# A change to a kernel

A Trainium2 kernel in raw Bass. Each change is traced through the code before it is run; then its result is given, and at the end why.

## The inputs

From the reference program:

~~~python
D_MODEL = 1024
BATCH = 1
SEQ = 1024
DEPTH = 1
N_META = 16
BLOCK_Q = 128
HEAD_DIM = 64
N_HEADS_DIFF = 8
DIFF_V_DIM = 2 * HEAD_DIM
D_QK_DIFF = 2 * N_HEADS_DIFF * HEAD_DIM
D_DIFF = N_HEADS_DIFF * DIFF_V_DIM
N_HEADS_SB = 16
D_SB = N_HEADS_SB * HEAD_DIM
D_FF = 4 * D_MODEL
ROPE_THETA = 10000.0
EPS = 1e-6
IN_SIZES = [D_QK_DIFF, D_QK_DIFF, D_DIFF, D_SB, D_SB, D_SB, D_MODEL, D_MODEL]
D_IN = sum(IN_SIZES)
kernel_name = "hybrid_diffattn_stickbreaking_gated"
_drawn_inputs = setup_inputs
def setup_inputs(seed: int = 0) -> dict:
    key = jax.random.key(seed)
    ks = jax.random.split(key, 16)
    nrm = jax.random.normal
    f32 = jnp.float32
    return {
        "x": nrm(ks[0], (BATCH, SEQ, D_MODEL), f32),
        "meta_tokens": nrm(ks[1], (N_META, D_MODEL), f32),
        "norm_mix_g": 1.0 + 0.02 * nrm(ks[2], (DEPTH, D_MODEL), f32),
        "w_in": nrm(ks[3], (DEPTH, D_MODEL, D_IN), f32) * D_MODEL ** -0.5,
        "lambda_q1": 0.1 * nrm(ks[4], (DEPTH, HEAD_DIM), f32),
        "lambda_k1": 0.1 * nrm(ks[5], (DEPTH, HEAD_DIM), f32),
        "lambda_q2": 0.1 * nrm(ks[6], (DEPTH, HEAD_DIM), f32),
        "lambda_k2": 0.1 * nrm(ks[7], (DEPTH, HEAD_DIM), f32),
        "subln_g": 1.0 + 0.02 * nrm(ks[8], (DEPTH, DIFF_V_DIM), f32),
        "w_out_a": nrm(ks[9], (DEPTH, D_DIFF, D_MODEL), f32) * D_DIFF ** -0.5,
        "w_out_b": nrm(ks[10], (DEPTH, D_SB, D_MODEL), f32) * D_SB ** -0.5,
        "w_out": nrm(ks[11], (DEPTH, D_MODEL, D_MODEL), f32) * D_MODEL ** -0.5,
        "norm_mlp_g": 1.0 + 0.02 * nrm(ks[12], (DEPTH, D_MODEL), f32),
        "w_up": nrm(ks[13], (DEPTH, D_MODEL, D_FF), f32) * D_MODEL ** -0.5,
        "w_down": nrm(ks[14], (DEPTH, D_FF, D_MODEL), f32) * D_FF ** -0.5,
        "norm_final_g": 1.0 + 0.02 * nrm(ks[15], (D_MODEL,), f32),
    }
def setup_inputs(seed=0):
    import zlib
    import numpy as np
    out = dict(_drawn_inputs(seed))
    spreads = {}
    factors = {'norm_mix_g': 3.14,
     'lambda_k1': 4.285,
     'lambda_q2': 4.548,
     'subln_g': 18.262,
     'norm_mlp_g': 10.147,
     'norm_final_g': 22.929}
    for name, (base, spread) in spreads.items():
        noise = np.random.default_rng([zlib.crc32(name.encode()), seed]).standard_normal(out[name].shape)
        drawn = base * np.exp(spread * noise) if base else spread * noise
        out[name] = __import__('jax').numpy.asarray(drawn.astype(out[name].dtype))
    for name, factor in factors.items():
        out[name] = (out[name] * factor).astype(out[name].dtype)
    return out
~~~

## The kernel

This version passes the check below. Parts that the changes do not touch are left out, as marked.

~~~python
from contextlib import ExitStack
import math
import numpy as np
import concourse.bass as bass
from concourse import mybir
F32 = mybir.dt.float32
F32R = mybir.dt.float32r
ALU = mybir.AluOpType
ACT = mybir.ActivationFunctionType
AXX = mybir.AxisListType.X
P = 128
BANK = 512
D = 1024
KT = D // P
META = 16
SEQ = 1024
L = META + SEQ
HD = 64
UNITS = 8
# ... lines 20 to 30 left out
QT = SEQ // P
KEY_TILES = QT + 1
def words(ap):
    return ap.bitcast(F32)
class Scratch:
# ... lines 36 to 44 left out
    def sb(self, name, shape, dt=F32):
        return self.ctx.enter_context(self.nc.sbuf_tensor(name, shape, dt))
    def sem(self, name):
        self.used.append(self.nc.alloc_semaphore(name))
        return self.used[-1]
    def sems(self, name, n):
        return [self.sem(f"{name}{i}") for i in range(n)]
# ... lines 52 to 54 left out
        sq = s.sb("n_sq", [P, D])
# ... lines 56 to 59 left out
        g_loaded = s.sem("n_g_loaded")
# ... lines 61 to 63 left out
        turned, hi_done, lo_done = s.sem("n_turned"), s.sem("n_hi_done"), s.sem("n_lo_done")
# ... lines 65 to 125 left out
def product3(pe, bank, w_hi, w_lo, x_hi, x_lo, kts, first=True, last=True):
    for n, kt in enumerate(kts):
        pe.matmul(bank, w_lo(kt), x_hi(kt), start=(first and n == 0), stop=False)
        pe.matmul(bank, w_hi(kt), x_lo(kt), start=False, stop=False)
        mm = pe.matmul(bank, w_hi(kt), x_hi(kt), start=False, stop=(last and n == len(kts) - 1))
    return mm
def stage_channels(nc, ps, tag, w_in, cols, chunk_lists, hn_hi, hn_lo, rope, store, gate=None):
# ... lines 133 to 135 left out
    wv = w_in.rearrange("(k p) n -> p k n", p=P)
    with Scratch(nc) as s:
        w_raw = [s.sb(f"{tag}_w_raw{i}", [P, KT, P]) for i in range(2)]
        w_hi = [s.sb(f"{tag}_w_hi{i}", [P, KT, P], F32R) for i in range(2)]
        w_lo = [s.sb(f"{tag}_w_lo{i}", [P, KT, P], F32R) for i in range(2)]
# ... lines 141 to 147 left out
        w_loaded = s.sems(f"{tag}_w_loaded", 2)
        w_hi_done, w_lo_done = s.sems(f"{tag}_w_hi_done", 2), s.sems(f"{tag}_w_lo_done", 2)
        tables = s.sem(f"{tag}_tables")
        mm_done = s.sem(f"{tag}_mm_done")
        swapped, sin_done, cos_done, added = (s.sem(f"{tag}_swapped"), s.sem(f"{tag}_sin_done"),
                                              s.sem(f"{tag}_cos_done"), s.sem(f"{tag}_added"))
        hi_done, lo_done = s.sem(f"{tag}_hi_done"), s.sem(f"{tag}_lo_done")
# ... lines 155 to 166 left out
                def body(u, last):
                    for w in range(2):
                        if not last:
                            sp.wait_ge(w_lo_done[w], u + 1)
                            load(u + 1, w)
                    for c, (w, t0, n) in enumerate(chunks):
                        if gate:
                            sp.wait_ge(hi_done, u * C + (c + 1))
                            for dst, p0, m in store(u, w, 0, t0, n):
                                sp.dma_start(dst, words(o_hi[p0:p0 + m, c, 0:n])).then_inc(hi_stored[c], 16)
                        else:
                            sp.wait_ge(lo_done, u * C + (c + 1))
                            for dst, p0, m in store(u, w, 0, t0, n):
                                sp.dma_start(dst, words(o_hi[p0:p0 + m, c, 0:n])).then_inc(hi_stored[c], 16)
                            for dst, p0, m in store(u, w, 1, t0, n):
                                sp.dma_start(dst, words(o_lo[p0:p0 + m, c, 0:n])).then_inc(lo_stored[c], 16)
# ... lines 183 to 213 left out
                def body(u, last):
                    split(u, 1)
                    for c in range(C + 1):
                        if rope and c < C:
                            swap(u, c)
                        if c == first_of[1] and not last:
                            split(u + 1, 0)
                        if rope and c >= 1:
                            high(u, c - 1)
                        if not rope and c < C:
                            high(u, c)
# ... lines 225 to 235 left out
                def body(u):
                    for c, (w, t0, n) in enumerate(chunks):
                        pool.wait_ge(swapped, u * C + (c + 1))
                        pool.tensor_tensor(rot2[:, c, 0:n], swp[:, c, 0:n], sin[:, t0:t0 + n],
                                           ALU.mult).then_inc(sin_done, 1)
# ... lines 241 to 256 left out
                def add(u, c):
                    w, t0, n = chunks[c]
                    dve.wait_ge(sin_done, u * C + (c + 1))
                    dve.wait_ge(cos_done, u * C + (c + 1))
                    dve.tensor_tensor(rot[:, c, 0:n], rot[:, c, 0:n], rot2[:, c, 0:n], ALU.add).then_inc(added, 1)
# ... lines 262 to 267 left out
                def body(u, last):
                    split(u, 1)
                    for c in range(C + 2):
                        if rope and c < C:
                            times_cos(u, c)
                        if c == first_of[1] and not last:
                            split(u + 1, 0)
                        if rope and 1 <= c <= C:
                            add(u, c - 1)
                        if rope and c >= 2:
                            low(u, c - 2)
                        if not rope and not gate and c < C:
                            low(u, c)
# ... lines 281 to 293 left out
                def body(u, first):
                    for c, (w, t0, n) in enumerate(chunks):
                        if c in first_of:
                            pe.wait_ge(w_lo_done[w], u + 1)
                        if not first:
                            pe.wait_ge(bank_free, u * C - C + c + 1)
                        mm = product3(pe, ps[c][:, 0:n],
                                      lambda k: w_hi[w][:, k, :], lambda k: w_lo[w][:, k, :],
                                      lambda k: hn_hi[:, k, t0:t0 + n], lambda k: hn_lo[:, k, t0:t0 + n], range(KT))
                        mm.then_inc(mm_done, 1)
# ... lines 304 to 306 left out
def stage_values(nc, ps, w_in, hn_hi, hn_lo, v_dram):
    T = QT + 1
# ... lines 309 to 311 left out
        w_raw = s.sb("v_w_raw", [P, KT, BANK])
        w_hi, w_lo = s.sb("v_w_hi", [P, KT, BANK], F32R), s.sb("v_w_lo", [P, KT, BANK], F32R)
        out = s.sb("v_out", [P, T, UPG, 2 * P], F32R)
        w_loaded = s.sem("v_w_loaded")
        w_hi_done, w_lo_done = s.sem("v_w_hi_done"), s.sem("v_w_lo_done")
        mm_done, hi_done, lo_done = s.sem("v_mm_done"), s.sem("v_hi_done"), s.sem("v_lo_done")
        stored = s.sems("v_stored", T)
        wv = w_in.rearrange("(k p) n -> p k n", p=P)
# ... lines 320 to 423 left out
    half = len(chunks) // 2
# ... lines 425 to 455 left out
def stage_diff(nc, ps, q_dram, k_dram, v_dram, o_dram, lams, subln_g, ident, ident_r, mask_r):
    EXP_LAG, MIX_LAG, LAG = 1, 2, 4
    S_BANKS, T_BANKS, PV_BANK, SUM_BANK = ps[0:4], ps[4:6], ps[6], ps[7]
    with Scratch(nc) as s:
# ... lines 460 to 479 left out
        small_loaded, prep = s.sem("d_small_loaded"), s.sem("d_prep")
# ... lines 481 to 507 left out
        with nc.Block() as block:
# ... lines 509 to 776 left out
            def _(pool):
                pool.wait_ge(lam_ready, 6)
                pool.partition_broadcast(neg_lam[:, :], lam_s[0:1, 5:6]).then_inc(lam_spread, 1)
                with pool.Fori(0, UNITS) as u:
                    for i in range(QT):
                        w = META + P * (i + 1)
# ... lines 783 to 789 stand in the diff
    GPU = 2 * GPH
    with Scratch(nc) as s:
# ... lines 792 to 796 left out
        at_lo = s.sb("s_at_lo", [P, 2, KEY_TILES, 2 * P], F32R)
# ... lines 798 to 804 stand in the diff
        pv_done, o_low_done, o_summed = s.sem("s_pv_done"), s.sem("s_o_low_done"), s.sem("s_o_summed")
        o_hi_done, o_lo_done = s.sem("s_o_hi_done"), s.sem("s_o_lo_done")
        o_stored = s.sems("s_o_stored", 4)
# ... lines 808 to 814 left out
        def run(eng, unit, flush):
            unit(0, 0, 0, True)
            unit(0, 1, 1, False)
            with eng.Fori(1, UNITS // 2) as v:
# ... lines 819 to 821 left out
        with nc.Block() as block:
            @block.sync
            def _(sp):
# ... lines 825 to 830 stand in the diff
                        for x, src in enumerate((o_hi, o_lo)):
                            sp.dma_start(o_dram[x, bass.ds(u * P, P), q * 2 * P:(q + 1) * 2 * P],
                                         words(src[:, q, :])).then_inc(o_stored[q], 16)
                with sp.Fori(0, UNITS // 2 - 1) as v:
                    for p in range(2):
                        sp.wait_ge(pv_done, (v * 2 + (p + 1)) * 8 + 2)
                        ub.load(sp, v * 2 + (p + 2), p, q_dram, k_dram, v_dram, UNITS)
                        stores(v * 2 + p)
                for p in range(2):
# ... lines 840 to 845 stand in the diff
                    i, h = n_item // 2, n_item % 2
# ... lines 847 to 850 left out
                    last = c == len(score_chunks(i)) - 1
# ... lines 852 to 1025 left out
def stage_constants(nc, ident, ident_r, causal_r, strict_r):
    with Scratch(nc) as s:
        masks = s.sb("c_masks", [P, 2, P])
        zeroed, selected, done = s.sem("c_zeroed"), s.sem("c_selected"), s.sem("c_done")
        with nc.Block() as block:
# ... lines 1031 to 1042 left out
            def _(dve):
                dve.wait_ge(selected, 3)
                dve.tensor_copy(ident_r[:, :], ident[:, :]).then_inc(done, 1)
# ... lines 1046 to 1180 stand in the diff
            def _(sp):
# ... lines 1182 to 1192 stand in the diff
                with sp.Fori(0, TP - 1) as v:
                    for p in range(2):
                        sp.wait_ge(mm_done, (v * 2 + p) * 2 + 2)
                        load_m(v * 2 + (p + 2), p)
            @block.scalar
            def _(act):
                def square(t, p):
                    act.wait_ge(added, t * 2 + 2)
                    act.activation(sq[:, :], h2[:, bass.ds(t, 1), :].rearrange("p o c -> p (o c)"), ACT.Square,
# ... lines 1202 to 1204 left out
                def high(t):
                    for k in range(KT):
                        if k % 4 == 0:
# ... lines 1208 to 1218 stand in the diff
                    square(v * 2 + 1, 1)
                    high(v * 2)
                    square(v * 2 + 2, 0)
                    high(v * 2 + 1)
                square(QT - 1, 1)
                high(QT - 2)
# ... lines 1225 to 1231 stand in the diff
                        dve.tensor_tensor(dst, ps[half][:, :], dst, ALU.add).then_inc(added, 1)
                def scale(t, p):
                    dve.wait_ge(squared, t + 1)
                    dve.tensor_scalar(ssum[:, p:p + 1], ssum[:, p:p + 1], 1.0 / D, EPS, ALU.mult, ALU.add).then_inc(mean_eps, 1)
# ... lines 1236 to 1238 left out
                    dve.tensor_scalar(y[:, p, :], h2[:, bass.ds(t, 1), :].rearrange("p o c -> p (o c)"),
                                      rstd[:, p:p + 1], None, ALU.mult).then_inc(scaled, 1)
                def low(t):
                    for k in range(KT):
                        if k % 4 == 0:
                            dve.wait_ge(hi_done, t * KT + (k + 4))
                        dve.scalar_tensor_tensor(out=hm_lo[:, k, bass.ds(t * P, P)],
# ... lines 1246 to 1268 stand in the diff
            @block.tensor
            def _(pe):
# ... lines 1271 to 1283 stand in the diff
                        pe.wait_ge(lo_done, t * KT)
                    for k in range(KT):
                        mm = pe.transpose(ps[4 + k // 4][:, (k % 4) * P:(k % 4 + 1) * P], y[:, p, k * P:(k + 1) * P],
                                          ident[:, :])
# ... lines 1288 to 1292 left out
                with pe.Fori(1, TP) as v:
                    product(v, v * 2, 0, False)
                    turn(v * 2 - 1, 1)
# ... lines 1296 to 1303 stand in the diff
        u_raw = [s.sb(f"f_u_raw{i}", [P, KT, P]) for i in range(2)]
# ... lines 1305 to 1315 stand in the diff
        up_done, relued, sqd, r_hi_done, r_lo_done = (s.sem("f_up_done"), s.sem("f_relued"), s.sem("f_sqd"),
                                                      s.sem("f_r_hi_done"), s.sem("f_r_lo_done"))
        down_done, added = s.sem("f_down_done"), s.sem("f_added")
        uv = w_up.rearrange("o (k p) n -> p (o k) n", p=P)
        dv = w_down.rearrange("o (g k p) n -> (o g) p k n", p=P, k=FT)
        UC = FT * CH
        DC = QT * 2
        with nc.Block() as block:
            @block.sync
            def _(sp):
                def load_u(g, f):
                    sp.dma_start(u_raw[f % 2][:, :, :], uv[:, :, bass.ds((g * FT + f) * P, P)]).then_inc(u_loaded[f % 2], 16)
                def body(g, last):
                    for f in range(FT):
                        if f < FT - 2 or not last:
                            sp.wait_ge(u_lo_done, g * FT + (f + 1))
                            load_u(g + 1 if f >= FT - 2 else g, (f + 2) % FT)
                        if f == 0:
                            sp.wait_ge(d_lo_done, g * 2 + 2)
                            sp.dma_start(d_raw[:, :, :], dv[g, :, :, 0:BANK]).then_inc(d_loaded, 16)
                        if f == 2:
                            sp.wait_ge(d_lo_done, g * 2 + 3)
                            sp.dma_start(d_raw[:, :, :], dv[g, :, :, BANK:D]).then_inc(d_loaded, 16)
# ... lines 1339 to 1344 left out
            def _(act):
# ... lines 1346 to 1349 left out
                def split_d(g, half):
                    act.wait_ge(d_loaded, (g * 2 + (half + 1)) * 16)
                    act.wait_ge(down_done, (g + 1) * DC)
                    act.activation(d_hi[half][:, :, :], d_raw[:, :, :], ACT.Copy).then_inc(d_hi_done, 1)
# ... lines 1354 to 1356 left out
                    act.activation(relu[:, n % 2, :], ps[n % 4][:, :], ACT.Relu).then_inc(relued, 1)
# ... lines 1358 to 1364 stand in the diff
                def body(g):
                    split_u(g, 0)
                    split_u(g, 1)
                    for n in range(UC):
                        rectify(g, n)
                        high(g, n)
                        if n in (1, 3):
                            split_u(g, n // 2 + 2)
                        if n in (2, 5):
                            split_d(g, n // 3)
# ... lines 1375 to 1377 left out
            def _(dve):
# ... lines 1379 to 1382 left out
                def split_d(g, half):
                    dve.wait_ge(d_hi_done, g * 2 + (half + 1))
                    dve.tensor_tensor(d_lo[half][:, :, :], d_raw[:, :, :], d_hi[half][:, :, :],
                                      ALU.subtract).then_inc(d_lo_done, 1)
                def square(g, n):
                    dve.wait_ge(relued, g * UC + (n + 1))
                    dve.scalar_tensor_tensor(out=sq[:, n % 2, :], in0=ps[n % 4][:, :], scalar=0.0,
                                             in1=relu[:, n % 2, :], op0=ALU.max, op1=ALU.mult).then_inc(sqd, 1)
# ... lines 1391 to 1398 stand in the diff
                    dst = h2[:, t, half * BANK:(half + 1) * BANK]
                    dve.tensor_tensor(dst, ps[4 + n % 4][:, :], dst, ALU.add).then_inc(added, 1)
                dve.sem_inc(added, 4)
                dve.sem_inc(d_lo_done, 2)
                with dve.Fori(0, GROUPS) as g:
# ... lines 1404 to 1415 left out
            def _(pe):
                def body(g, first):
                    for n in range(UC):
# ... lines 1419 to 1423 left out
                        product3(pe, ps[n % 4][:, :], lambda k: u_hi[f % 2][:, k, :], lambda k: u_lo[f % 2][:, k, :],
                                 lambda k: hm_hi[:, k, c * BANK:(c + 1) * BANK],
                                 lambda k: hm_lo[:, k, c * BANK:(c + 1) * BANK], range(KT)).then_inc(up_done, 1)
                    for n in range(DC):
# ... lines 1428 to 1430 left out
                        pe.wait_ge(added, g * DC + (n + 1))
# ... lines 1432 to 1438 stand in the diff
                            mm = pe.matmul(o, x(r_hi), d_hi[half][:, k, :], start=False, stop=(k == FT - 1))
                        mm.then_inc(down_done, 1)
                body(0, True)
                with pe.Fori(1, GROUPS) as g:
                    body(g, False)
def stage_final(nc, final_g, h2, out):
    with Scratch(nc) as s:
        g = s.sb("z_g", [P, D])
        sq = s.sb("z_sq", [P, 2, D])
        ssum, rstd = s.sb("z_ssum", [P, QT]), s.sb("z_rstd", [P, QT])
        g_loaded, squared, normed, stored = s.sem("z_g_loaded"), s.sem("z_squared"), s.sem("z_normed"), s.sem("z_stored")
# ... lines 1450 to 1478 left out
def layer(nc, a, cos, sin, out):
    with ExitStack() as keep:
        def sb(name, shape, dt=F32):
            return keep.enter_context(nc.sbuf_tensor(name, shape, dt))
        ps = [keep.enter_context(nc.psum_tensor(f"bank{i}", [P, BANK], F32)) for i in range(8)]
        ident, ident_r = sb("ident", [P, P]), sb("ident_r", [P, P], F32R)
        causal_r, strict_r = sb("causal_r", [P, P], F32R), sb("strict_r", [P, P], F32R)
        q_dram = [nc.dram_tensor(f"q_scratch{b}", (UNITS, 2, 2, HD, SEQ), F32).ap() for b in range(2)]
        k_dram = [nc.dram_tensor(f"k_scratch{b}", (UNITS, 2, 2, HD, L), F32).ap() for b in range(2)]
        v_dram = nc.dram_tensor("v_scratch", (2 * UNITS, L, 2 * P), F32).ap()
        o_dram = [nc.dram_tensor(f"o_scratch{b}", (2, D, SEQ), F32).ap() for b in range(2)]
        m_dram = nc.dram_tensor("m_scratch", (2, D, SEQ), F32).ap()
        gate_dram = nc.dram_tensor("gate_scratch", (2, D, SEQ), F32).ap()
        w_in = a["w_in"].rearrange("o k n -> (o k) n")
        stage_constants(nc, ident, ident_r, causal_r, strict_r)
        with Scratch(nc) as s:
# ... lines 1495 to 1508 left out
            stage_channels(nc, ps, "pg", w_in, (GA_COL, GB_COL), (Q_CHUNKS, Q_CHUNKS), hn_hi, hn_lo,
                           None, place_gate, gate=True)
            stage_values(nc, ps, w_in, hn_hi, hn_lo, v_dram)
# ... lines 1512 to 1524 stand in the diff
def rope_tables():
# ... lines 1526 to 1529 left out
def kernel(**inputs):
# ... lines 1531 to 1538 left out
    for name, table in zip(("rope_cos", "rope_sin"), rope_tables()):
        arrays[name] = table
        tables.append(nc.dram_tensor(name, table.shape, F32, kind="ExternalInput").ap())
# ... lines 1542 to 1545 left out
~~~

## The check

Each version is built for the chip and then run in the instruction-level simulator with its race detector on. The run must end, and the outputs must be finite and agree with the reference within bounds. A version can fail by a data race, a semaphore race, a deadlock, NaN or inf, wrong values, a read of memory that it has not written, or a refusal by the build. The simulator fills memory that was never written with NaN and refuses most reads of bytes that still belong to an earlier tile.

## Change 1, to the kernel above

~~~diff
--- before.py
+++ after.py
@@ -783,7 +783,7 @@
                         pool.wait_ge(inverted, (u * QT + i) * 2 + 1)
                         pool.tensor_tensor(probs[i][:, 0, 0:w], probs[i][:, 0, 0:w], weight[:, i, 0:1].broadcast_to([P, w]),
                                            ALU.mult).then_inc(scaled, 1)
-def stage_stick(nc, ps, q_dram, k_dram, v_dram, o_dram, ident, ident_r, mask_r):
+def stage_stick(nc, ps, q_dram, k_dram, v_dram, o_dram, ident, ident_r, mask_r, oa_dram, oa_early):
     ITEMS = 2 * QT
     LAG, RING = 3, 4
     S_BANKS, T_BANKS, PV_BANKS = ps[0:4], ps[4:6], ps[6:8]
@@ -798,7 +798,7 @@
         o_low = s.sb("s_o_low", [P, 2 * P])
         o_sum = s.sb("s_o_sum", [P, 2 * P])
         o_hi, o_lo = s.sb("s_o_hi", [P, 4, 2 * P], F32R), s.sb("s_o_lo", [P, 4, 2 * P], F32R)
-        prep = s.sem("s_prep")
+        prep, early_loaded = s.sem("s_prep"), s.sem("s_early_loaded")
         scored, split = s.sem("s_scored"), s.sem("s_split")
         scanned, taken = s.sem("s_scanned"), s.sem("s_taken")
         turned, at_hi_done, at_lo_done = s.sem("s_turned"), s.sem("s_at_hi_done"), s.sem("s_at_lo_done")
@@ -825,6 +825,10 @@
                 sp.wait_ge(prep, 2)
                 ub.load(sp, 0, 0, q_dram, k_dram, v_dram, UNITS)
                 ub.load(sp, 1, 1, q_dram, k_dram, v_dram, UNITS)
+                for n, dst in enumerate(oa_early):
+                    c, x = n // 2, n % 2
+                    sp.dma_start(words(dst[:, :, :]), oa_dram[x, :, c * BANK:(c + 1) * BANK].rearrange(
+                        "(k p) t -> p k t", p=P)).then_inc(early_loaded, 16)
                 def stores(u):
                     for q in range(4):
                         sp.wait_ge(o_lo_done, u * 4 + (q + 2))
@@ -840,6 +844,7 @@
                     stores(UNITS - 2 + p)
                 for q in range(4):
                     sp.wait_ge(o_stored[q], 32 * (UNITS + 1))
+                sp.wait_ge(early_loaded, 16 * len(oa_early))
             @block.tensor
             def _(pe):
                 def score(p, u, n_item, c, k0, n):
@@ -1046,135 +1051,181 @@
                 dve.tensor_copy(causal_r[:, :], masks[:, 0, :]).then_inc(done, 1)
                 dve.tensor_copy(strict_r[:, :], masks[:, 1, :]).then_inc(done, 1)
                 dve.wait_ge(done, 3)
-def stage_merge(nc, ps, w_out_a, w_out_b, oa_dram, ob_dram, gate_dram, m_dram):
+def stage_merge(nc, ps, w_out_a, w_out_b, w_out, o_a, ob_dram, gate_dram, oa_dram, m_dram):
     CH = 2
+    VP = KT // 2
     with Scratch(nc) as s:
-        o = [[s.sb(f"m_o{b}{x}", [P, KT, SEQ], F32R) for x in range(2)] for b in range(2)]
-        w_raw = [s.sb(f"m_w_raw{b}", [P, KT, P]) for b in range(2)]
-        w_hi = [s.sb(f"m_w_hi{b}", [P, KT, P], F32R) for b in range(2)]
-        w_lo = [s.sb(f"m_w_lo{b}", [P, KT, P], F32R) for b in range(2)]
-        gates = [s.sb(f"m_gate{b}", [P, SEQ]) for b in range(2)]
-        part = s.sb("m_part", [P, CH, BANK])
+        o_b = [s.sb(f"m_ob{x}", [P, KT, SEQ], F32R) for x in range(2)]
+        w_raw = [s.sb(f"m_w_raw{p}", [P, KT, P]) for p in range(2)]
+        w_hi = [s.sb(f"m_w_hi{p}", [P, KT, P], F32R) for p in range(2)]
+        w_lo = [s.sb(f"m_w_lo{p}", [P, KT, P], F32R) for p in range(2)]
+        gates = [s.sb(f"m_gate{p}", [P, SEQ]) for p in range(2)]
+        part = s.sb("m_part", [P, KT, SEQ])
+        out_raw = s.sb("m_out_raw", [P, D])
         m_hi, m_lo = s.sb("m_hi", [P, CH, BANK], F32R), s.sb("m_lo", [P, CH, BANK], F32R)
-        o_loaded = [[s.sem(f"m_o_loaded{b}{c}") for c in range(CH)] for b in range(2)]
+        a_loaded, b_loaded = s.sem("m_a_loaded"), s.sem("m_b_loaded")
         w_loaded, g_loaded = s.sems("m_w_loaded", 2), s.sems("m_g_loaded", 2)
-        w_hi_done, w_lo_done = s.sems("m_w_hi_done", 2), s.sems("m_w_lo_done", 2)
+        w_hi_done, w_lo_done = s.sem("m_w_hi_done"), s.sem("m_w_lo_done")
         mm_done, gated, added = s.sem("m_mm_done"), s.sem("m_gated"), s.sem("m_added")
         hi_done, lo_done, stored = s.sem("m_hi_done"), s.sem("m_lo_done"), s.sems("m_stored", CH)
+        out_loaded, out_hi_done, out_lo_done = s.sem("m_out_loaded"), s.sem("m_out_hi_done"), s.sem("m_out_lo_done")
         wv = [w.rearrange("o (k p) n -> p (o k) n", p=P) for w in (w_out_a, w_out_b)]
-        ov = [x.rearrange("x (k p) t -> x p k t", p=P) for x in (oa_dram, ob_dram)]
+        out_v = w_out.rearrange("o (k p) n -> p (o k) n", p=P)
+        oa_v, ob_v = (x.rearrange("x (k p) t -> x p k t", p=P) for x in (oa_dram, ob_dram))
+        def tile_of(x, k, c):
+            return x[:, bass.ds(k, 1), c * BANK:(c + 1) * BANK].rearrange("p o c -> p (o c)")
+        def col(x, k):
+            return x[:, bass.ds(k, 1), :].rearrange("p o c -> p (o c)")
         with nc.Block() as block:
             @block.sync
             def _(sp):
-                def load_w(u, b):
-                    sp.dma_start(w_raw[b][:, :, :], wv[b][:, :, bass.ds(u * P, P)]).then_inc(w_loaded[b], 16)
-                def load_g(u, b):
-                    sp.dma_start(gates[b][:, :], gate_dram[b, bass.ds(u * P, P), :]).then_inc(g_loaded[b], 16)
-                load_w(0, 0)
+                def load_w(b, u, p):
+                    sp.dma_start(w_raw[p][:, :, :], wv[b][:, :, bass.ds(u * P, P)]).then_inc(w_loaded[p], 16)
+                def load_g(b, u, p):
+                    sp.dma_start(gates[p][:, :], gate_dram[b, bass.ds(u * P, P), :]).then_inc(g_loaded[p], 16)
+                def body(b, v, last):
+                    for p in range(2):
+                        u, n = v * 2 + p, v * 2 + (p + KT * b)
+                        ahead = (b, u + 2) if not last else (1, p) if b == 0 else None
+                        if ahead:
+                            sp.wait_ge(w_lo_done, n + 1)
+                            load_w(*ahead, p)
+                        if b == 0:
+                            for x in range(2):
+                                sp.dma_start(words(o_b[x][:, bass.ds(u, 1), :]),
+                                             ob_v[x, :, bass.ds(u, 1), :]).then_inc(b_loaded, 16)
+                            sp.wait_ge(gated, n * CH + (2 * CH + CH))
+                        else:
+                            for c in range(CH):
+                                sp.wait_ge(lo_done, u * CH + (c + 1))
+                                for x, src in enumerate((m_hi, m_lo)):
+                                    sp.dma_start(m_dram[x, bass.ds(u * P, P), c * BANK:(c + 1) * BANK],
+                                                 words(src[:, c, :])).then_inc(stored[c], 16)
+                            sp.wait_ge(added, u * CH + CH)
+                        if ahead:
+                            load_g(*ahead, p)
+                        if b == 1 and not (last and p == 1):
+                            sp.wait_ge(out_lo_done, u * 2 + 2)
+                            load_out(u + 1)
+                def load_out(u):
+                    sp.dma_start(out_raw[:, :], out_v[:, bass.ds(u, 1), :]).then_inc(out_loaded, 16)
+                load_w(0, 0, 0)
+                load_g(0, 0, 0)
+                load_w(0, 1, 1)
+                sp.dma_start(words(o_a[1][1][:, :, :]), oa_v[1, :, :, BANK:SEQ]).then_inc(a_loaded, 16)
+                load_g(0, 1, 1)
                 for b in range(2):
-                    for c in range(CH):
-                        for x in range(2):
-                            sp.dma_start(words(o[b][x][:, :, c * BANK:(c + 1) * BANK]),
-                                         ov[b][x, :, :, c * BANK:(c + 1) * BANK]).then_inc(o_loaded[b][c], 16)
+                    with sp.Fori(0, VP - 1) as v:
+                        body(b, v, False)
+                    body(b, VP - 1, True)
                     if b == 0:
-                        load_w(0, 1)
-                        load_g(0, 0)
-                        load_g(0, 1)
-                def body(u, last):
-                    if not last:
-                        for b in range(2):
-                            sp.wait_ge(w_lo_done[b], u + 1)
-                            load_w(u + 1, b)
-                    for c in range(CH):
-                        sp.wait_ge(lo_done, u * CH + (c + 1))
-                        for x, src in enumerate((m_hi, m_lo)):
-                            sp.dma_start(m_dram[x, bass.ds(u * P, P), c * BANK:(c + 1) * BANK],
-                                         words(src[:, c, :])).then_inc(stored[c], 16)
-                    if not last:
-                        for b in range(2):
-                            sp.wait_ge(gated, (u + 1) * 4)
-                            load_g(u + 1, b)
-                with sp.Fori(0, KT - 1) as u:
-                    body(u, False)
-                body(KT - 1, True)
+                        load_out(0)
                 for c in range(CH):
                     sp.wait_ge(stored[c], 32 * (KT + 1))
             @block.scalar
             def _(act):
-                def body(u):
-                    for b in range(2):
-                        act.wait_ge(w_loaded[b], u * 16 + 16)
-                        act.wait_ge(mm_done, u * 4 + (2 * b + 2))
-                        act.activation(w_hi[b][:, :, :], w_raw[b][:, :, :], ACT.Copy).then_inc(w_hi_done[b], 1)
-                        if b == 0:
-                            pass
-                    for c in range(CH):
-                        act.wait_ge(added, u * CH + (c + 1))
-                        act.wait_ge(stored[c], u * 32 + 32)
-                        act.activation(m_hi[:, c, :], part[:, c, :], ACT.Copy).then_inc(hi_done, 1)
-                act.sem_inc(mm_done, 4)
+                def split_w(v, p, b):
+                    act.wait_ge(w_loaded[p], v * 16 + (VP * b + 1) * 16)
+                    act.wait_ge(mm_done, v * 2 * CH + (p + KT * b) * CH + CH)
+                    act.activation(w_hi[p][:, :, :], w_raw[p][:, :, :], ACT.Copy).then_inc(w_hi_done, 1)
+                def body(b, v, last):
+                    for p in range(2):
+                        if p == 0:
+                            split_w(v, 1, b)
+                        elif not last:
+                            split_w(v + 1, 0, b)
+                        if b == 1:
+                            u = v * 2 + p
+                            act.wait_ge(out_loaded, u * 16 + 16)
+                            act.wait_ge(mm_done, KT * CH + 2 * CH)
+                            for half in range(2):
+                                act.activation(col(o_a[1][half], u), out_raw[:, half * BANK:(half + 1) * BANK],
+                                               ACT.Copy).then_inc(out_hi_done, 1)
+                            for c in range(CH):
+                                act.wait_ge(added, u * CH + (c + 1))
+                                act.wait_ge(stored[c], u * 32 + 32)
+                                act.activation(m_hi[:, c, :], tile_of(part, u, c), ACT.Copy).then_inc(hi_done, 1)
+                act.sem_inc(mm_done, 2 * CH)
                 for c in range(CH):
                     act.sem_inc(stored[c], 32)
-                with act.Fori(0, KT) as u:
-                    body(u)
+                split_w(0, 0, 0)
+                with act.Fori(0, VP) as v:
+                    body(0, v, False)
+                with act.Fori(0, VP - 1) as v:
+                    body(1, v, False)
+                body(1, VP - 1, True)
             @block.vector
             def _(dve):
-                with dve.Fori(0, KT) as u:
-                    for b in range(2):
-                        dve.wait_ge(w_hi_done[b], u + 1)
-                        dve.tensor_tensor(w_lo[b][:, :, :], w_raw[b][:, :, :], w_hi[b][:, :, :],
-                                          ALU.subtract).then_inc(w_lo_done[b], 1)
-                        dve.wait_ge(g_loaded[b], u * 16 + 16)
-                        if b == 0:
+                def split_w(v, p, b):
+                    dve.wait_ge(w_hi_done, v * 2 + (p + KT * b + 1))
+                    dve.tensor_tensor(w_lo[p][:, :, :], w_raw[p][:, :, :], w_hi[p][:, :, :],
+                                      ALU.subtract).then_inc(w_lo_done, 1)
+                def body(b, v, last):
+                    for p in range(2):
+                        u, n = v * 2 + p, v * 2 + (p + KT * b)
+                        if p == 0:
+                            split_w(v, 1, b)
+                        elif not last:
+                            split_w(v + 1, 0, b)
+                        if b == 1:
+                            for half in range(2):
+                                dve.wait_ge(out_hi_done, u * 2 + (half + 1))
+                                dve.tensor_tensor(col(o_a[0][half], u), out_raw[:, half * BANK:(half + 1) * BANK],
+                                                  col(o_a[1][half], u), ALU.subtract).then_inc(out_lo_done, 1)
+                        dve.wait_ge(g_loaded[p], v * 16 + (VP * b + 1) * 16)
+                        for c in range(CH):
+                            dve.wait_ge(mm_done, n * CH + (2 * CH + c + 1))
+                            gate = gates[p][:, c * BANK:(c + 1) * BANK]
+                            if b == 0:
+                                dve.tensor_tensor(tile_of(part, u, c), ps[2 * p + c][:, :], gate, ALU.mult).then_inc(gated, 1)
+                            else:
+                                dve.tensor_tensor(gate, ps[2 * p + c][:, :], gate, ALU.mult).then_inc(gated, 1)
+                                dve.wait_ge(gated, n * CH + (2 * CH + c + 1))
+                                dve.tensor_tensor(tile_of(part, u, c), tile_of(part, u, c), gate,
+                                                  ALU.add).then_inc(added, 1)
+                        if b == 1:
                             for c in range(CH):
-                                dve.wait_ge(mm_done, u * 4 + (c + 5))
-                                dve.tensor_tensor(part[:, c, :], ps[c][:, :], gates[0][:, c * BANK:(c + 1) * BANK],
-                                                  ALU.mult).then_inc(gated, 1)
-                    for c in range(CH):
-                        dve.wait_ge(mm_done, u * 4 + (c + 7))
-                        dve.tensor_tensor(gates[1][:, c * BANK:(c + 1) * BANK], ps[2 + c][:, :],
-                                          gates[1][:, c * BANK:(c + 1) * BANK], ALU.mult).then_inc(gated, 1)
-                        dve.wait_ge(gated, u * 4 + (c + 3))
-                        dve.tensor_tensor(part[:, c, :], part[:, c, :], gates[1][:, c * BANK:(c + 1) * BANK],
-                                          ALU.add).then_inc(added, 1)
-                    for c in range(CH):
-                        dve.wait_ge(hi_done, u * CH + (c + 1))
-                        dve.wait_ge(stored[c], u * 32 + 32)
-                        dve.tensor_tensor(m_lo[:, c, :], part[:, c, :], m_hi[:, c, :],
-                                          ALU.subtract).then_inc(lo_done, 1)
+                                dve.wait_ge(hi_done, u * CH + (c + 1))
+                                dve.wait_ge(stored[c], u * 32 + 32)
+                                dve.tensor_tensor(m_lo[:, c, :], tile_of(part, u, c), m_hi[:, c, :],
+                                                  ALU.subtract).then_inc(lo_done, 1)
+                dve.sem_inc(gated, 2 * CH)
+                split_w(0, 0, 0)
+                with dve.Fori(0, VP) as v:
+                    body(0, v, False)
+                with dve.Fori(0, VP - 1) as v:
+                    body(1, v, False)
+                body(1, VP - 1, True)
             @block.tensor
             def _(pe):
-                def body(u, first):
-                    for b in range(2):
-                        pe.wait_ge(w_lo_done[b], u + 1)
-                        for c in range(CH):
-                            if first:
-                                pe.wait_ge(o_loaded[b][c], 32)
-                            else:
-                                pe.wait_ge(gated, u * 4 - 4 + (2 * b + c + 1))
-                            product3(pe, ps[2 * b + c][:, :], lambda k: w_hi[b][:, k, :], lambda k: w_lo[b][:, k, :],
-                                     lambda k: o[b][0][:, k, c * BANK:(c + 1) * BANK],
-                                     lambda k: o[b][1][:, k, c * BANK:(c + 1) * BANK], range(KT)).then_inc(mm_done, 1)
-                body(0, True)
-                with pe.Fori(1, KT) as u:
-                    body(u, False)
-def stage_residual(nc, ps, x, w_out, mlp_g, m_dram, ident, h2, hm_hi, hm_lo):
+                for b in range(2):
+                    if b == 1:
+                        pe.wait_ge(b_loaded, 2 * KT * 16)
+                    with pe.Fori(0, VP) as v:
+                        for p in range(2):
+                            n = v * 2 + (p + KT * b)
+                            pe.wait_ge(w_lo_done, n + 1)
+                            for c in range(CH):
+                                if b == 0 and c == 1:
+                                    pe.wait_ge(a_loaded, 16)
+                                pe.wait_ge(gated, n * CH + (c + 1))
+                                xs = ([(lambda k, x=x: o_a[c][x][:, k, :]) for x in range(2)] if b == 0 else
+                                      [(lambda k, x=x: o_b[x][:, k, c * BANK:(c + 1) * BANK]) for x in range(2)])
+                                product3(pe, ps[2 * p + c][:, :], lambda k: w_hi[p][:, k, :],
+                                         lambda k: w_lo[p][:, k, :], xs[0], xs[1], range(KT)).then_inc(mm_done, 1)
+def stage_residual(nc, ps, x, w_hi, w_lo, mlp_g, m_dram, ident, h2, hm_hi, hm_lo):
     with Scratch(nc) as s:
-        w_raw = s.sb("r_w_raw", [P, KT, BANK])
-        w_hi, w_lo = s.sb("r_w_hi", [P, KT, D], F32R), s.sb("r_w_lo", [P, KT, D], F32R)
         m = [[s.sb(f"r_m{p}{q}", [P, KT, P], F32R) for q in range(2)] for p in range(2)]
         sq = s.sb("r_sq", [P, D])
         ssum, rstd = s.sb("r_ssum", [P, 2]), s.sb("r_rstd", [P, 2])
         y = s.sb("r_y", [P, 2, D])
         g = s.sb("r_g", [P, KT])
-        w_loaded, x_loaded, m_loaded, g_loaded = (s.sem("r_w_loaded"), s.sem("r_x_loaded"),
-                                                  s.sems("r_m_loaded", 2), s.sem("r_g_loaded"))
-        w_hi_done, w_lo_done = s.sem("r_w_hi_done"), s.sem("r_w_lo_done")
+        x_loaded, m_loaded, g_loaded = s.sems("r_x_loaded", 2), s.sems("r_m_loaded", 2), s.sem("r_g_loaded")
         mm_done, added, squared, scaled = s.sem("r_mm_done"), s.sem("r_added"), s.sem("r_squared"), s.sem("r_scaled")
         mean_eps, rooted, inverted = s.sem("r_mean_eps"), s.sem("r_rooted"), s.sem("r_inverted")
         turned, hi_done, lo_done = s.sem("r_turned"), s.sem("r_hi_done"), s.sem("r_lo_done")
-        wv = w_out.rearrange("o (k p) n -> p (o k) n", p=P)
         mv = m_dram.rearrange("x (k p) t -> x p k t", p=P)
+        xv = x[0].rearrange("(t p) c -> p t c", p=P)
         TP = QT // 2
         with nc.Block() as block:
             @block.sync
@@ -1182,11 +1233,8 @@
                 def load_m(t, p):
                     for q in range(2):
                         sp.dma_start(words(m[p][q][:, :, :]), mv[q, :, :, bass.ds(t * P, P)]).then_inc(m_loaded[p], 16)
-                sp.dma_start(w_raw[:, :, :], wv[:, :, 0:BANK]).then_inc(w_loaded, 16)
+                    sp.dma_start(h2[:, bass.ds(t, 1), :], xv[:, bass.ds(t, 1), :]).then_inc(x_loaded[p], 16)
                 load_m(0, 0)
-                sp.wait_ge(w_lo_done, KT)
-                sp.dma_start(w_raw[:, :, :], wv[:, :, BANK:D]).then_inc(w_loaded, 16)
-                sp.dma_start(h2[:, :, :], x[0].rearrange("(t p) c -> p t c", p=P)).then_inc(x_loaded, 16)
                 sp.dma_start(g[:, :], mlp_g.rearrange("o (k p) -> p (o k)", p=P),
                              allow_slow_non_contiguous=True).then_inc(g_loaded, 16)
                 load_m(1, 1)
@@ -1208,11 +1256,6 @@
                             act.wait_ge(turned, t * 2 + (k // 4 + 1))
                         act.activation(hm_hi[:, k, bass.ds(t * P, P)], ps[4 + k // 4][:, (k % 4) * P:(k % 4 + 1) * P],
                                        ACT.Copy, scale=g[:, k:k + 1]).then_inc(hi_done, 1)
-                for half in range(2):
-                    act.wait_ge(w_loaded, 16 * (half + 1))
-                    for k in range(KT):
-                        act.activation(w_hi[:, k, half * BANK:(half + 1) * BANK], w_raw[:, k, :],
-                                       ACT.Copy).then_inc(w_hi_done, 1)
                 act.wait_ge(g_loaded, 16)
                 square(0, 0)
                 with act.Fori(0, TP - 1) as v:
@@ -1225,7 +1268,8 @@
                 high(QT - 1)
             @block.vector
             def _(dve):
-                def add(t):
+                def add(v, t, p):
+                    dve.wait_ge(x_loaded[p], v * 16 + 16)
                     for half in range(2):
                         dve.wait_ge(mm_done, t * 2 + (half + 1))
                         dst = h2[:, bass.ds(t, 1), half * BANK:(half + 1) * BANK].rearrange("p o c -> p (o c)")
@@ -1246,23 +1290,17 @@
                                                  in0=ps[4 + k // 4][:, (k % 4) * P:(k % 4 + 1) * P],
                                                  scalar=g[:, k:k + 1], in1=hm_hi[:, k, bass.ds(t * P, P)],
                                                  op0=ALU.mult, op1=ALU.subtract).then_inc(lo_done, 1)
-                for half in range(2):
-                    for k in range(KT):
-                        dve.wait_ge(w_hi_done, half * KT + k + 1)
-                        dve.tensor_tensor(w_lo[:, k, half * BANK:(half + 1) * BANK], w_raw[:, k, :],
-                                          w_hi[:, k, half * BANK:(half + 1) * BANK], ALU.subtract).then_inc(w_lo_done, 1)
-                dve.wait_ge(x_loaded, 16)
                 dve.wait_ge(g_loaded, 16)
-                add(0)
+                add(0, 0, 0)
                 scale(0, 0)
                 with dve.Fori(0, TP - 1) as v:
-                    add(v * 2 + 1)
+                    add(v, v * 2 + 1, 1)
                     scale(v * 2 + 1, 1)
                     low(v * 2)
-                    add(v * 2 + 2)
+                    add(v + 1, v * 2 + 2, 0)
                     scale(v * 2 + 2, 0)
                     low(v * 2 + 1)
-                add(QT - 1)
+                add(TP - 1, QT - 1, 1)
                 scale(QT - 1, 1)
                 low(QT - 2)
                 low(QT - 1)
@@ -1271,13 +1309,11 @@
                 def product(v, t, p, first):
                     pe.wait_ge(m_loaded[p], (v + 1) * 32)
                     for half in range(2):
-                        if first:
-                            pe.wait_ge(w_lo_done, KT * (half + 1))
-                        else:
+                        if not first:
                             pe.wait_ge(added, t * 2 - 2 + (half + 1))
                         product3(pe, ps[half][:, :], lambda k: m[p][0][:, k, :], lambda k: m[p][1][:, k, :],
-                                 lambda k: w_hi[:, k, half * BANK:(half + 1) * BANK],
-                                 lambda k: w_lo[:, k, half * BANK:(half + 1) * BANK], range(KT)).then_inc(mm_done, 1)
+                                 lambda k: w_hi[half][:, k, :],
+                                 lambda k: w_lo[half][:, k, :], range(KT)).then_inc(mm_done, 1)
                 def turn(t, p, first=False):
                     pe.wait_ge(scaled, t + 1)
                     if not first:
@@ -1296,8 +1332,8 @@
                     product(v, v * 2 + 1, 1, False)
                     turn(v * 2, 0)
                 turn(QT - 1, 1)
-def stage_mlp(nc, ps, w_up, w_down, h2, hm_hi, hm_lo):
-    FT = 4
+def stage_mlp(nc, ps, w_up, w_down, h2, hm_hi, hm_lo, wide):
+    FT = KT // 2
     GROUPS = D_FF // (FT * P)
     CH = 2
     with Scratch(nc) as s:
@@ -1305,11 +1341,9 @@
         u_hi = [s.sb(f"f_u_hi{i}", [P, KT, P], F32R) for i in range(2)]
         u_lo = [s.sb(f"f_u_lo{i}", [P, KT, P], F32R) for i in range(2)]
         d_raw = s.sb("f_d_raw", [P, FT, BANK])
-        d_hi = [s.sb(f"f_d_hi{i}", [P, FT, BANK], F32R) for i in range(2)]
-        d_lo = [s.sb(f"f_d_lo{i}", [P, FT, BANK], F32R) for i in range(2)]
+        d_hi, d_lo, r_hi, r_lo = [[w[:, i * FT:(i + 1) * FT, :] for i in range(2)] for w in wide]
         relu = s.sb("f_relu", [P, 2, BANK])
         sq = s.sb("f_sq", [P, 2, BANK])
-        r_hi, r_lo = s.sb("f_r_hi", [P, FT, SEQ], F32R), s.sb("f_r_lo", [P, FT, SEQ], F32R)
         u_loaded, d_loaded = s.sems("f_u_loaded", 2), s.sem("f_d_loaded")
         u_hi_done, u_lo_done, d_hi_done, d_lo_done = (s.sem("f_u_hi_done"), s.sem("f_u_lo_done"),
                                                       s.sem("f_d_hi_done"), s.sem("f_d_lo_done"))
@@ -1358,7 +1392,7 @@
                 def high(g, n):
                     f, c = n // CH, n % CH
                     act.wait_ge(sqd, g * UC + (n + 3))
-                    act.activation(r_hi[:, f, c * BANK:(c + 1) * BANK], sq[:, n % 2, :], ACT.Copy).then_inc(r_hi_done, 1)
+                    act.activation(r_hi[c][:, f, :], sq[:, n % 2, :], ACT.Copy).then_inc(r_hi_done, 1)
                 act.sem_inc(up_done, 4)
                 act.sem_inc(down_done, DC)
                 act.sem_inc(sqd, 2)
@@ -1391,8 +1425,8 @@
                 def low(g, n):
                     f, c = n // CH, n % CH
                     dve.wait_ge(r_hi_done, g * UC + (n + 1))
-                    dve.tensor_tensor(r_lo[:, f, c * BANK:(c + 1) * BANK], sq[:, n % 2, :],
-                                      r_hi[:, f, c * BANK:(c + 1) * BANK], ALU.subtract).then_inc(r_lo_done, 1)
+                    dve.tensor_tensor(r_lo[c][:, f, :], sq[:, n % 2, :],
+                                      r_hi[c][:, f, :], ALU.subtract).then_inc(r_lo_done, 1)
                 def add(g, n):
                     t, half = n // 2, n % 2
                     dve.wait_ge(down_done, g * DC + (DC + n + 1))
@@ -1432,7 +1466,7 @@
                         for k in range(FT):
                             if n == 0:
                                 pe.wait_ge(r_lo_done, g * UC + (k + 1) * CH)
-                            x = lambda a: a[:, k, t * P:(t + 1) * P]
+                            x = lambda a: a[t * P // BANK][:, k, t * P % BANK:t * P % BANK + P]
                             o = ps[4 + n % 4][:, :]
                             pe.matmul(o, x(r_lo), d_hi[half][:, k, :], start=(k == 0), stop=False)
                             pe.matmul(o, x(r_hi), d_lo[half][:, k, :], start=False, stop=False)
@@ -1512,13 +1546,16 @@
         stage_diff(nc, ps, q_dram[0], k_dram[0], v_dram, o_dram[0],
                    [a["lambda_q1"], a["lambda_k1"], a["lambda_q2"], a["lambda_k2"]], a["subln_g"],
                    ident, ident_r, causal_r)
-        stage_stick(nc, ps, q_dram[1], k_dram[1], v_dram, o_dram[1], ident, ident_r, strict_r)
-        stage_merge(nc, ps, a["w_out_a"], a["w_out_b"], o_dram[0], o_dram[1], gate_dram, m_dram)
+        wide = [sb(f"wide{i}", [P, KT, BANK], F32R) for i in range(3)]
+        stage_stick(nc, ps, q_dram[1], k_dram[1], v_dram, o_dram[1], ident, ident_r, strict_r, o_dram[0], wide)
+        wide.append(sb("wide3", [P, KT, BANK], F32R))
+        stage_merge(nc, ps, a["w_out_a"], a["w_out_b"], a["w_out"], [wide[0:2], wide[2:4]], o_dram[1], gate_dram,
+                    o_dram[0], m_dram)
         h2 = sb("h2", [P, QT, D])
         with Scratch(nc) as s:
             hm_hi, hm_lo = s.sb("hm_hi", [P, KT, SEQ], F32R), s.sb("hm_lo", [P, KT, SEQ], F32R)
-            stage_residual(nc, ps, a["x"], a["w_out"], a["norm_mlp_g"], m_dram, ident, h2, hm_hi, hm_lo)
-            stage_mlp(nc, ps, a["w_up"], a["w_down"], h2, hm_hi, hm_lo)
+            stage_residual(nc, ps, a["x"], wide[2:4], wide[0:2], a["norm_mlp_g"], m_dram, ident, h2, hm_hi, hm_lo)
+            stage_mlp(nc, ps, a["w_up"], a["w_down"], h2, hm_hi, hm_lo, wide)
         stage_final(nc, a["norm_final_g"], h2, out)
 INPUTS = ["x", "meta_tokens", "norm_mix_g", "w_in", "lambda_q1", "lambda_k1", "lambda_q2", "lambda_k2", "subln_g",
           "w_out_a", "w_out_b", "w_out", "norm_mlp_g", "w_up", "w_down", "norm_final_g"]
~~~

### Trace

1. Hunks in order.
- `stage_stick` takes `oa_dram, oa_early`, adds `early_loaded`, three DMAs into wide tiles, and a final wait of 48.
- `stage_merge` becomes two passes. It has new `part` [P,KT,SEQ], `out_raw`, `o_b`, single `w_hi_done`/`w_lo_done`, and banks 2p+c. It also splits `w_out` into `o_a`.
- `stage_residual` drops its weight preparation. It loads x per tile on `x_loaded[p]`, and `add` gains `v` and `p`.
- `stage_mlp` puts d_hi, d_lo, r_hi and r_lo in slices of `wide`.
- `layer` allocates `wide0..3`, each [P,8,512] F32R.

2. Placement. Early n=0,1,2 give (c,x) = (0,0),(0,1),(1,0) into wide0..2. The merge loads `oa_v[1, :, :, BANK:SEQ]` into `o_a[1][1]`, which is wide3. With `[wide[0:2], wide[2:4]]`, `o_a[c][x]` matches every load. `early_loaded` is waited for only at its full 48, so no partial sum is read. PE waits for `a_loaded` 16 before c=1.

3. Space in the merge, in bytes per partition: wide 65536, o_b 65536, w tiles 24576, gates 8192, part 32768, out_raw 4096, m_hi/m_lo 8192, constants 2048. The total is 210944. The Trainium skill's SBUF page gives 224 KiB less 16 KiB, which is about 208 KiB. It fits by about 1,900. The MLP stage sums to 64+32+64+24+8+8+2 = 202 KiB and fits. The stick total cannot be formed because its allocation lines are left out.

4. Is a merge weight tile overwritten early? ACT `split_w` for n waits for mm_done n*2+2, less the seed of 4, so products of items 0..n-2 are done.
- n=0: 2, met by the seed.
- n=8 (`split_w(4,0,0)`, first of b=1): w_loaded[0] 80, mm_done 18, so real 14, items 0..6. Buffer 0 was last used by item 6.
- n=15: 32, real 28, items 0..13.
The `w_raw` reload waits for w_lo_done n+1, after ACT and DVE have both read it. `w_hi_done` reaches 1+8+7 = 16, matching the 16 splits.

5. Banks and gates. PE waits for gated n*2+c+1, less 4, which means item n-2 chunk c has been evacuated from bank 2p+c. `load_g` waits for gated n*2+6, so item n is finished with `gates[p]`. That item waited for `g_loaded[p]`, so one gate DMA is in flight per semaphore. In b=1 the product into `gate` is followed by `wait_ge(gated, n * CH + (2 * CH + c + 1))`, covering the same-engine read.

6. Are `o_a` tiles overwritten while PE reads them? ACT writes wide2/3 after `mm_done` 20, real 16, so all of b=0 is complete. DVE writes wide0/1 after `out_hi_done`, which follows that. Residual takes `wide[2:4]` as hi and `wide[0:2]` as lo, which agrees. `out_raw` is reloaded after out_lo_done u*2+2. `b_loaded` is waited for only at its total, 256.

7. Deadlock in the merge? SP at item n issues the load for n+2 before waiting for gated(n). DVE at n needs only the split of n+1, issued at n-1. At the pass turn, u=6 and u=7 load (1,0) and (1,1). In b=1, `load_out(u + 1)` follows lo_done(u), which ACT and DVE reach without it. Each item's pair of stores on `stored[c]` is seen by ACT and DVE before the next item's pair. No cycle appears.

8. `load_out` copies a [P,1,D] view into `out_raw[:, :]`, shape [P,D]. Element counts agree at 1024 per partition. The Trainium skill does not say whether the builder requires equal ranks for a DMA, so a small doubt of refusal remains.

9. Residual, x loads. `load_m(t,p)` issues two m DMAs and then `sp.dma_start(h2[...]).then_inc(x_loaded[p], 16)`. The next on the same p is issued after `sp.wait_ge(mm_done, (v * 2 + p) * 2 + 2)`. Does that wait show that the earlier x DMA has landed?
- v=0,p=0: mm_done 2 means product(0), which waited for `m_loaded[0]` 32 alone, with `first` skipping `added`. Nothing in it waits for `x_loaded[0]`. SP then issues x(2), also on x_loaded[0].
- DVE `add(0,0,0)` waits for `x_loaded[0]` 16. Unless DVE's earlier wait for `g_loaded` already covers x(0), engine completions of x(0) and x(2) can together fill the 16.
- Middle, t=3: product(3) waits for `added` 5 then 6, which is add(2), which waited for x_loaded[0] 32. Tile 3's x is on x_loaded[1], waited for only by add(3). SP can issue x(5) with x(3) outstanding.
- Last trip, v=2,p=1: t=5 has product(5) after add(4). x(7) can join x(5).

10. Does queue order close this? All are SP DMAs, but the Trainium skill's DMA page says completion is not FIFO per issuing engine. It also says two DMAs in flight sharing one semaphore let a wait pass before the first has landed. `g_loaded` is another DMA, waited for by ACT and DVE, and not by PE. No printed line orders x(t) before the issue of x(t+2). By contrast `m_loaded[p]` is safe, since product(t) itself waits for its full count.

11. The h2 destinations are distinct tiles, so x(2) does not overwrite x(0). The damage is that add(t) may read h2 bytes still being written. The cause is the ambiguous count.

12. MLP. `d_hi, d_lo, r_hi, r_lo` each unpack one wide tile into [P,4,512] halves. `r_hi[c][:, f, :]` and `a[t * P // BANK]` agree: t=5 gives half 1, column 128. Up products of a group follow the previous down products on PE, so r_hi reuse stays ordered through relued and sqd.

13. Weighing. The merge counts close. The rank mismatch in `load_out` is a lesser doubt for the build. The dominant fault is `x_loaded[p]`, shared by two unordered DMAs with an intermediate wait, present on the first trip whatever the timing. The forecast is a semaphore race reported in the residual stage.

Verdict before the run: it fails with a semaphore race (chance of passing: 17 in 100).

### Result

The version failed with a semaphore race.

~~~text
SemaphoreRace: SP (I-11614) increments semaphore 101:r_x_loaded1 from 16 to 32 and is not ordered after DVE (I-14231)'s wait for it >= 16, which can be met by SP (I-11549) (incremented it to 16) and also by this update: on hardware the wait may pass after either.
~~~

## Trying a fix

Step 9 found this fault. On `x_loaded[1]`, SP I-11549 (16) is x(1), SP I-11614 (32) is x(3), and DVE I-14231 is `add(v, v * 2 + 1, 1)` at v=0. SP must instead wait for `added`, which DVE raises after its wait on `x_loaded[p]`.

~~~diff
--- before.py
+++ after.py
@@ -1241,5 +1241,5 @@
                 with sp.Fori(0, TP - 1) as v:
                     for p in range(2):
-                        sp.wait_ge(mm_done, (v * 2 + p) * 2 + 2)
+                        sp.wait_ge(added, (v * 2 + p) * 2 + 2)
                         load_m(v * 2 + (p + 2), p)
             @block.scalar
~~~

Count 2t+2 of `added` ends `add(t)`, which waited for `x_loaded[p]` and for `mm_done` 2t+2. Both x(t+2) and the reuse of `m[p]` are thus ordered, on both parities. No cycle shows: `add(t)` needs only loads up to t, and `low(t - 2)` before it needs `turn(t - 2)`, issued ahead of `product(t)`. The remaining risk is a wrong value or race in the MLP or left-out lines, hidden by this report. Chance of passing: 87 in 100.

The patched version passed the check.

The pass confirms that the single wait on `added` is enough for the checker; it was not run on a chip. The patch cures the fault, since SP cannot issue x of tile t+2 until DVE has passed its wait for tile t. It gives up one overlap: the reload of `m[p]`, which needed `mm_done` alone, now also waits for `add(t)`. The x loads stay per tile.

## Why change 1 failed

The deciding rule stands behind the message: an increment that a `>=` wait did not count, and that could also meet it in place of those it counted, must be ordered after that wait or after the increments it counted. Its chip side is on the Trainium skill's DMA page: two DMAs in flight on one semaphore can fill a count before the first has landed. On a chip `add` could read stale `h2`. The old kernel had one x DMA and one wait for 16.

The trace in hindsight. The forecast was right. Steps 9 and 10 decided it, with the right cause.

The message names `r_x_loaded1`, with tiles 1 and 3. Step 9 worked that semaphore at tiles 3 and 5 and at tiles 5 and 7, and the first trip on `x_loaded[0]` at tiles 0 and 2. Why the checker named tile 1's first is not shown.

Steps 5 and 7 have false words.
- Step 5: "`load_g` waits for gated n*2+6" holds for b=0. For b=1 the wait is `added` at u*2+2, which also follows the gate read.
- Step 7: "DVE at n needs only the split of n+1". It also waits for `g_loaded` and `mm_done`, and in b=1 for `out_hi_done`, `gated`, `hi_done` and `stored`. What is issued at n-1 is the load for n+1; ACT and DVE split it at n. In b=1 SP waits for `lo_done` and `added`, not for `gated`.

Step 9's `first` for product 0 rests on a call left out of print. So does the place of `turn(0)` ahead of `product(2)`, which the argument against a cycle in the patch uses. The pass of the patched version settles step 8's shape doubt and whether the stick stage fits, though its total stays unformed.

To carry over. When one bulk load becomes per-tile DMAs on alternating semaphores, check that each reissue is ordered after the consumer's wait on that same semaphore, or after the earlier increments that this wait counts. A wait on an engine whose own order follows neither of them does not do it.
